# A change to a kernel

A Trainium2 kernel in Tile. Each change is traced through the code before it is run; then its result is given, and at the end why.

## The inputs

From the reference program:

~~~python
D_MODEL = 1024
BATCH = 1
SEQ = 256
DEPTH = 1
HEAD_DIM = 64
N_SWA_HEADS = 8
N_SWA_KV = 2
WINDOW = 128
BLOCK = 128
N_DSA_HEADS = 4
N_IDX_HEADS = 4
IDX_DIM = 64
TOPK_MAX = 256
N_MEM_HEADS = 4
MEM_LEN = 256
N_BRANCH = 3
D_FF = 4 * D_MODEL
ROPE_THETA = 10000.0
EPS = 1e-6
SWA_WIDTH = N_SWA_HEADS * HEAD_DIM
SWA_KV_WIDTH = N_SWA_KV * HEAD_DIM
DSA_WIDTH = N_DSA_HEADS * HEAD_DIM
MEM_WIDTH = N_MEM_HEADS * HEAD_DIM
IN_SPLITS = (SWA_WIDTH, SWA_KV_WIDTH, SWA_KV_WIDTH,
             DSA_WIDTH, HEAD_DIM, HEAD_DIM,
             N_IDX_HEADS * IDX_DIM, IDX_DIM, N_IDX_HEADS,
             MEM_WIDTH, N_BRANCH * D_MODEL)
D_IN = sum(IN_SPLITS)
DEPTH_2 = 2
N_A_LAYERS = DEPTH_2 // 2
N_B_LAYERS = DEPTH_2 - N_A_LAYERS
DN_ALPHA = (2.0 * DEPTH_2) ** 0.25
DN_BETA = (8.0 * DEPTH_2) ** -0.25
LN_EPS = 1e-5
FFN_DIM = int(math.ceil(8 * D_MODEL / 3 / 256)) * 256
SGU_HIDDEN = 4 * D_MODEL
SGU_HALF = SGU_HIDDEN // 2
SGU_GROUPS = 8
SGU_CHUNK = 128
N_HEADS = 16
def setup_inputs(seed=0):
    out = dict(first_inputs(seed))
    for name, value in second_inputs(seed + 1).items():
        if name != "x":
            out[name + "_2"] = value
    return out
def setup_inputs(seed=0):
    import zlib
    import numpy as np
    out = dict(_drawn_inputs(seed))
    spreads = {}
    factors = {'g_mix': 3.291,
     'b_gate': 8.0,
     'sinks': 23.624,
     'g_mem': 8.0,
     'g_mlp': 3.131,
     'g_final': 2.758,
     'rel_table_2': 4.062,
     'sgu_ln_g_2': 8.0,
     'sgu_ln_b_2': 51.02,
     'sgu_b_s_2': 4.737,
     'cmp_b1_2': 22.891}
    for name, (base, spread) in spreads.items():
        noise = np.random.default_rng([zlib.crc32(name.encode()), seed]).standard_normal(out[name].shape)
        drawn = base * np.exp(spread * noise) if base else spread * noise
        out[name] = jnp.asarray(drawn.astype(out[name].dtype))
    for name, factor in factors.items():
        out[name] = (out[name] * factor).astype(out[name].dtype)
    return out
~~~

## The kernel

This version passes the check below. Parts that the changes do not touch are left out, as marked.

~~~python
import math
from contextlib import ExitStack
import numpy as np
import concourse.bass as bass
import concourse.tile as tile
from concourse import mybir
import concourse._compat as _compat
def _quiet(msg, *args, **kwargs):
    pass
_compat.warn_once_per_call_stack = _quiet
_compat.log.warn_once_per_call_stack = _quiet
try:
    bass.log.warn_once_per_call_stack = _quiet
except Exception:
    pass
F32 = mybir.dt.float32
F32R = mybir.dt.float32r
I32 = mybir.dt.int32
AF = mybir.ActivationFunctionType
OP = mybir.AluOpType
AX = mybir.AxisListType
S = 256
D = 1024
KT = 8
EPS = 1e-6
LN_EPS = 1e-5
ALPHA = float(np.float32(4.0 ** 0.25))
BIG = 1e30
REPL = -3e38
RAW = 5
class Null:
    def __getattr__(self, n):
        return self
    def __call__(self, *a, **k):
        return self
    def __getitem__(self, i):
        return self
    def __enter__(self):
        return self
    def __exit__(self, *a):
        return False
def flat(t):
    return t.rearrange("p a b -> p (a b)")
def consts():
    f = np.float32
    p = np.arange(128)[:, None]
    j = np.arange(128)[None, :]
    cols, parts, n = {}, [], 0
    tri = np.where(j <= p, 0.0, BIG)
    upper = np.where(j > p, 0.0, BIG)
    dist = 255 - np.arange(384)
    nf = np.maximum(dist, 1).astype(f)
    large = 16 + (np.log(nf / f(16)) / f(math.log(8)) * f(16)).astype(np.int32)
    bucket = np.where(dist < 16, dist, np.minimum(large, 31))
    hot = np.zeros((128, 384))
    hot[:32] = (np.arange(32)[:, None] == bucket[None, :]) & (dist >= 0)[None, :]
    for name, a in (
        ("ident", p == j),
        ("tril_t", p <= j),
        ("rowok", p <= 96),
        ("swa", np.concatenate([tri, upper, tri], 1)),
        ("causal", np.concatenate([tri, np.zeros((128, 128)), tri], 1)),
        ("inv", np.power(10000.0, -np.arange(32) / 32.0)[None, :].repeat(128, 0)),
        ("hot", hot),
    ):
        cols[name] = (n, n + a.shape[1])
        parts.append(a.astype(f))
        n += a.shape[1]
    return np.ascontiguousarray(np.concatenate(parts, 1)), cols
class Stream:
    def __init__(self, nc, raw, hi, lo, specs, pin):
        self.nc = nc
        self.dry = specs is None
        self.specs = [] if self.dry else specs
        self.i = self.nd = self.np = 0
        self.pin = pin
        self.r, self.t = {}, {}
        self.nr = 0
        if not self.dry:
            self.raw = [raw.tile([128, 1024], F32, name=f"wr{i}") for i in range(RAW)]
            self.bufs = []
            self.add(hi, lo, 6)
    def add(self, hi, lo, n):
        if not self.dry:
            new = []
            for i in range(n):
                k = len(self.bufs) + i
                new.append((hi.tile([128, 1024], F32R, name=f"wh{k}"), lo.tile([128, 1024], F32R, name=f"wl{k}")))
            self.bufs = new + self.bufs
    def load(self):
        ap, a, b = self.specs[self.nd // 2]
        i = self.nd % 2
        r = self.raw[self.nd % RAW][:, :a // 2 * b].rearrange("p (a b) -> p a b", b=b)
        self.nc.sync.dma_start(r, ap[:, i * a // 2:(i + 1) * a // 2])
        self.r[self.nd] = r
        self.nd += 1
    def prep(self):
# ... lines 98 to 102 left out
        for i in range(2):
            v = self.r.pop(2 * self.np + i)
            buf = self.bufs.pop(0)
            self.bufs.append(buf)
            h, l = (x[:, :a // 2 * b].rearrange("p (a b) -> p a b", b=b) for x in buf)
            self.nc.scalar.copy(h, v)
            out.append((v, h, l))
        self.np += 1
        i = self.np - 1
        yield
        self.t[i] = []
        for v, h, l in out:
            self.nc.vector.tensor_sub(l, v, h.bitcast(F32))
            self.t[i].append((h, l))
    def pump(self, ahead=1):
        if self.dry:
            return
        n = len(self.specs)
        while True:
            while self.nd < 2 * n and self.nd - 2 * self.np < RAW:
                self.load()
            if self.np >= min(n, self.i + ahead):
                return
            for _ in self.prep():
                pass
    def get(self, w, r0, nk, c0, c1, pump=True):
        if self.dry:
            ap = w[r0:r0 + nk * 128, c0:c1].rearrange("(k p) n -> p k n", p=128)
            self.specs.append((ap, nk, c1 - c0))
            return [(Null(), Null()), (Null(), Null())]
        self.i += 1
        if pump or self.np < self.i:
            self.pump()
        return self.t.pop(self.i - 1)
class Ker:
    def __init__(self, tc, nc, I, C, ccols, out, specs):
        self.tc, self.nc, self.I, self.C, self.cc, self.out, self.specs = tc, nc, I, C, ccols, out, specs
        self.dry = specs is None
    def pool(self, name, bufs=1, **k):
        return Null() if self.dry else self.tc.tile_pool(name=name, bufs=bufs, **k)
    def run(self, stop=None):
        self.stop = stop
        with ExitStack() as es:
            P = lambda n, b=1, **k: es.enter_context(self.pool(n, b, **k))
# ... lines 147 to 155 left out
    def manual(self, *engines):
        return Null() if self.dry else self.tc.manual_schedule(engines=set(engines))
    def pin(self, i):
        if not self.dry:
            self.tc.keep_in_program_order(i)
    def bank(self, tag="u"):
        return self.ps.tile([128, 512], F32, name=tag, tag=tag)
    def big(self, shape, dt=F32):
        return self.bp.tile(shape, dt, name="big", tag="big")
    def med(self, shape, dt=F32):
        return self.mp.tile(shape, dt, name="med", tag="med")
    def t2(self, shape, dt=F32):
        return self.tp.tile(shape, dt, name="t2", tag="t2")
    def small(self, n=1, name="s"):
        return self.sm.tile([128, n], F32, name=f"{name}{n}", tag=f"{name}{n}")
    def new_xT(self):
        return self.big([128, KT, S], F32R), self.big([128, KT, S], F32R)
    def load_cst(self, names, tile):
        a, b = self.cc[names[0]][0], self.cc[names[-1]][1]
        self.nc.scalar.dma_start(tile[:, :b - a], self.C[:, a:b])
        for n in names:
            self.c[n] = tile[:, self.cc[n][0] - a:self.cc[n][1] - a]
    def cst(self, n):
        return self.c[n]
    def col(self, n, k):
        g, r = self.vec[n]
        return self.vt[g][:, r + k:r + k + 1]
    def dump(self, name, rows):
        if self.stop == name:
            for t in range(2):
                self.nc.sync.dma_start(self.out[0, t * 128:(t + 1) * 128], rows(t))
            return True
    def vectors(self, names, q):
        nc, I = self.nc, self.I
        v = self.med([128, 128])
        r = 0
        g = len(self.vt)
        for n in names:
            ap = I[n]
            ap = ap.rearrange({1: "a -> a", 2: "a b -> (a b)", 3: "a b c -> (a b c)"}[len(ap.shape)])
            m = ap.shape[0] // 128
            q.dma_start(v[r:r + m], ap.rearrange("(r p) -> r p", p=128))
            self.vec[n] = (g, r)
            r += m
        t = self.cp.tile([128, r], F32, name=f"vt{g}")
        self.vt.append(t)
        def put():
            ps = self.bank()
            nc.tensor.transpose(ps[:, :r], v[:r], self.ident[:r, :r])
            nc.scalar.copy(t, ps[:, :r])
        return put
    def mm3(self, out, lh, ll, rh, rl, start, stop, **k):
        mm = self.nc.tensor.matmul
        mm(out, lh, rh, start=start, stop=False, **k)
        mm(out, lh, rl, start=False, stop=False, **k)
        mm(out, ll, rh, start=False, stop=stop, **k)
    def up(self, w, xh, xl, ps):
        for _ in self.up_steps(w, xh, xl, ps):
            pass
    def up_steps(self, w, xh, xl, ps):
        for f in range(2):
            o = ps[:, f * S:(f + 1) * S]
            fs = slice(f * 128, (f + 1) * 128)
            for k in range(KT):
                wh, wl = w[k // 4]
                self.mm3(o, wh[:, k % 4, fs], wl[:, k % 4, fs], xh[:, k], xl[:, k], k == 0, k == KT - 1)
                if k % 4 == 3:
                    yield
    def row(self, ws, xh, xl, out, t):
        ts = slice(t * 128, (t + 1) * 128)
        k = 0
        nk = KT // len(ws)
        for wh, wl in ws:
            for i in range(nk):
                self.mm3(out, xh[:, k, ts], xl[:, k, ts], wh[:, i], wl[:, i], k == 0, k == KT - 1)
                k += 1
    def down(self, w, hh, hl, acc, t, first, last):
        ts = slice(t * 128, (t + 1) * 128)
        mm = self.nc.tensor.matmul
        for k, (wh, wl) in enumerate(w):
            st, en = first and k == 0, last and k == 1
            for a, b, s, e in ((hh, wh, st, False), (hh, wl, False, False), (hl, wh, False, en)):
                for n in range(2):
                    mm(acc[t][n], a[:, k, ts], b[:, 0, n * 512:(n + 1) * 512], start=s, stop=e)
    def down_last(self, ws, hs, acc, t):
        ts = slice(t * 128, (t + 1) * 128)
        for n, c0, c1 in ((0, 0, 512), (1, 0, 512)):
            for i, (w, (hh, hl)) in enumerate(zip(ws, hs)):
                for k, (wh, wl) in enumerate(w):
                    ns = slice(n * 512 + c0, n * 512 + c1)
                    self.mm3(acc[t][n][:, c0:c1], hh[:, k, ts], hl[:, k, ts], wh[:, 0, ns], wl[:, 0, ns], False,
                             i == 1 and k == 1, skip_group_check=c0 > 0)
    def split(self, h, l, x):
        self.nc.scalar.copy(h, x)
        return self.nc.vector.tensor_sub(l, x, h.bitcast(F32))
    def rsqrt(self, nhs, side=iter(())):
        nc = self.nc
        ys = [(nh, self.small(name="nwy"), self.small(name="nwa")) for nh in nhs]
        for nh, y, a in ys:
            nc.vector.tensor_scalar(y.bitcast(I32), nh.bitcast(I32), -0.5, 519526879.0, op0=OP.mult, op1=OP.add)
        for _ in range(3):
            for nh, y, a in ys:
                nc.vector.tensor_scalar(a, y, y, nh, op0=OP.mult, op1=OP.mult)
            next(side, None)
            for nh, y, a in ys:
                nc.vector.tensor_scalar(y, a, 1.5, y, op0=OP.add, op1=OP.mult)
            next(side, None)
        for _ in side:
            pass
        return [y for nh, y, a in ys]
    def rms_rows(self, xs, ns, part=None, pin=False):
        nc = self.nc
        mvs = [self.stats(x, D, part, pin) for x in xs]
        nhs = [self.small(name="nh") for _ in xs]
        for mv, nh in zip(mvs, nhs):
            nc.vector.tensor_scalar(nh, mv[:, 0:1], mv[:, 0:1], mv[:, 1:2], op0=OP.mult, op1=OP.add)
        for nh in nhs:
            nc.vector.tensor_scalar(nh, nh, -0.5, -0.5 * EPS, op0=OP.mult, op1=OP.add)
        for x, n, y in zip(xs, ns, self.rsqrt(nhs)):
            for h in range(2):
                hs = slice(h * 512, (h + 1) * 512)
                nc.vector.tensor_scalar(n[:, hs], x[:, hs], y, None, op0=OP.mult)
    def stats(self, x, width, part=None, pin=False):
        nc = self.nc
        cuts = [0, 512, 768, 1024] if width == D else list(range(0, width + 1, 512))
        m = len(cuts) - 1
        st, mv = self.small(m * 6, "bst"), self.small(2, "bmv")
        for i, (c0, c1) in enumerate(zip(cuts, cuts[1:])):
            if part:
                part(c0, c1)
            b = nc.vector.bn_stats(st[:, 6 * i:6 * i + 6], x[:, c0:c1])
            if pin and i == 0:
                self.pin(b)
        nc.vector.bn_aggr(mv, st)
        return mv
    def ln_rows(self, x, width, part=None):
        nc = self.nc
        mv, nh = self.stats(x, width, part), self.small(name="nh")
        nc.vector.tensor_scalar(nh, mv[:, 1:2], -0.5, -0.5 * LN_EPS, op0=OP.mult, op1=OP.add)
        y, = self.rsqrt([nh])
        for c in range(0, width, 512):
            nc.vector.tensor_scalar(x[:, c:c + 512], x[:, c:c + 512], mv[:, 0:1], y, op0=OP.subtract, op1=OP.mult)
    def norm_T(self, n, t, g, b, x, act=False):
        nc = self.nc
        xh, xl = x
        ts = slice(t * 128, (t + 1) * 128)
        y = self.med([128, KT, 128])
        for h in range(4):
# ... lines 304 to 307 left out
            for j in range(2):
                k = 2 * h + j
                p = ps[:, j * 128:(j + 1) * 128]
                sc = act or h % 2
                if b is None and sc:
                    nc.scalar.activation(y[:, k], p, AF.Copy, scale=g(k))
                elif b is None:
# ... lines 315 to 317 left out
                else:
                    nc.vector.tensor_scalar(y[:, k], p, g(k), b(k), op0=OP.mult, op1=OP.add)
        for h in range(4):
            ks = slice(2 * h, 2 * h + 2)
            end = self.split(xh[:, ks, ts], xl[:, ks, ts], y[:, ks])
        return end
    def weave(self, prev, A, B, nxt):
# ... lines 325 to 342 left out
    def first(self, f, t):
        if self.dry:
            return f(t)
        with self.tc.high_priority(100):
            return f(t)
    def accs(self):
        return [[self.bank("acc") for _ in range(2)] for _ in range(2)]
    def ff(self, x, ups, act, wd, acc, hooks={}):
        nc, W = self.nc, self.W
        xh, xl = x
        n = wd.shape[0] // 256
        m = 2 // len(ups)
        c1 = 256 * m
        def dn(c, pump=True):
            return W.get(wd, c * 256, 2, 0, D, pump)
        nk = KT // m
        ws = [W.get(ups[0], 0, nk, 0, c1)]
        yield
        for u in range(len(ups)):
            for k in range(0, KT, nk):
                if u or k:
                    ws.append(W.get(ups[u], k * 128, nk, 0, c1, False))
        pcs = sum(ws, [])
        np_ = len(pcs) // len(ups)
        rows = []
        for t in range(2):
            ps = self.bank()
            for u in range(len(ups)):
                self.row(pcs[u * np_:(u + 1) * np_], xh, xl, ps[:, u * c1:(u + 1) * c1], t)
            rows.append(ps)
            yield
        W.pump()
        y = [act(ps[:, :c1], ps[:, c1:], 1) for ps in rows]
        q = []
        for i in range(m):
            h, l = self.hl()
            ps = self.bank()
            for f in range(2):
                for t in range(2):
                    o = f * S + t * 128
                    nc.tensor.transpose(ps[:, o:o + 128], y[t][:, (2 * i + f) * 128:(2 * i + f + 1) * 128], self.ident)
            self.split(flat(h), flat(l), ps)
            q.append((h, l))
        for c in range(m, n):
            ws = [W.get(w, 0, KT, c * 256, (c + 1) * 256) for w in ups]
            pss = [self.bank() for _ in ups]
            for w, ps in zip(ws, pss):
                self.up(w, xh, xl, ps)
            yv = act(pss[0], pss[-1], 0)
            h, l = self.hl()
            self.split(flat(h), flat(l), yv)
            q.append((h, l))
            if c in hooks:
                hooks[c]()
            if c < n - 1 or len(q) > 2:
                w = dn(c - m)
                h = q.pop(0)
                for t in range(2):
                    self.down(w, *h, acc, t, c == m, False)
        ws = [dn(n - 2), dn(n - 1)]
        W.pump(2)
        for t in range(2):
            yield
            self.down_last(ws, q, acc, t)
        yield
    def relu2(self, p, _, rows):
        nc = self.nc
        r = self.t2([128, 512], F32)
        y = self.t2([128, 512], F32)
        nc.scalar.activation(r, p, AF.Relu)
        nc.vector.tensor_mul(y, r, r)
        return y
    def swiglu(self, p, p3, rows):
        nc = self.nc
        n = 256 if rows else 512
        r = self.t2([128, 512], F32)
        y = self.t2([128, 512], F32)
        nc.scalar.activation(r[:, :n], p, AF.Silu)
        nc.vector.tensor_mul(y[:, :n], p3, r[:, :n])
        return y[:, :n]
    def hl(self):
        return (self.t2([128, 2, S], F32R), self.t2([128, 2, S], F32R))
    def rope_tables(self, p, pos):
        nc = self.nc
        posf = p.tile([128, 2], F32, name="posf")
        self.pin(nc.vector.tensor_copy(posf, pos))
        r = p.tile([128, 2, 32], F32, name="ang")
        q = p.tile([128, 2, 32], F32, name="angq")
        for t in range(2):
            nc.vector.tensor_scalar(r[:, t], self.cst("inv"), posf[:, t:t + 1], None, op0=OP.mult)
        magic = 12582912.0
        nc.vector.tensor_scalar(q, r, 1.0 / (2 * math.pi), magic, op0=OP.mult, op1=OP.add)
        nc.vector.tensor_scalar(q, q, magic, None, op0=OP.subtract)
        c1 = 6.28125
        c2 = float((np.array(2 * math.pi - c1, np.float32).view(np.int32) & ~np.int32(0xfff)).view(np.float32))
        c3 = float(np.float32(2 * math.pi - c1 - c2))
        for c in (c1, c2, c3):
            nc.vector.scalar_tensor_tensor(r, q, -c, r, op0=OP.mult, op1=OP.add)
        pif = 3.1415925
        nc.vector.tensor_scalar(r, r, pif, -pif, op0=OP.min, op1=OP.max)
        cosT = p.tile([128, 2, 64], F32, name="cosT")
        sinT = p.tile([128, 2, 64], F32, name="sinT")
        nc.scalar.activation(sinT[:, :, 32:64], r, AF.Sin)
        nc.scalar.activation(q, r, AF.Abs)
        nc.vector.tensor_scalar(q, q, -1.0, math.pi / 2, op0=OP.mult, op1=OP.add)
        nc.scalar.activation(cosT[:, :, 0:32], q, AF.Sin)
        nc.vector.tensor_copy(cosT[:, :, 32:64], cosT[:, :, 0:32])
        nc.vector.tensor_scalar(sinT[:, :, 0:32], sinT[:, :, 32:64], -1.0, None, op0=OP.mult)
        return cosT, sinT
    def rope(self, P, c0, nh, out, tmp, o0=0, paired=False):
        nc = self.nc
        n = nh * 64
        for t in range(2):
            x = P[:, t, c0:c0 + n].rearrange("p (h d) -> p h d", d=64)
            if paired:
                v = lambda a: a[:, t, o0:o0 + n].rearrange("p (j h d) -> p h j d", d=64, h=2)
# ... lines 459 to 465 left out
            o, m = v(out), v(tmp)
            lo, hi = slice(0, 32), slice(32, 64)
            nc.vector.tensor_mul(o, x, bc(self.cosT, slice(0, 64)))
            nc.vector.tensor_mul(sub(m, lo), sub(x, hi), bc(self.sinT, lo))
            nc.vector.tensor_mul(sub(m, hi), sub(x, lo), bc(self.sinT, hi))
            nc.vector.tensor_add(out[:, t, o0:o0 + n], out[:, t, o0:o0 + n], tmp[:, t, o0:o0 + n])
    def pair_T(self, src, dst, scale=1.0):
        ps = self.bank()
        for t in range(2):
            self.nc.tensor.transpose(ps[:, t * 128:(t + 1) * 128], src(t), self.ident)
        self.nc.scalar.activation(dst, ps[:, :S], AF.Copy, scale=scale)
    def heads(self, H, nk, score, mask, init, nm, den, vop):
        nc = self.nc
        nb = nk // 128
        G = min(H, 8 // nb)
        po = self.bank("acc")
        for h0 in range(0, H, G):
            PT = self.med([128, 8, 128])
            for h in range(h0, h0 + G):
                ps = self.bank("acc")
                score(h, ps[:, :nk])
                e = self.t2([128, 256], F32)
                m = nm[:, h:h + 1]
                if mask is None:
                    nc.vector.tensor_reduce(m, ps[:, :nk], axis=AX.X, op=OP.min)
                    src = ps[:, :nk]
                else:
                    src = self.t2([128, 256], F32)[:, :nk]
                    nc.vector.tensor_tensor_reduce(src, ps[:, :nk], mask(h), 1.0, init(h), op0=OP.add, op1=OP.min,
                                                   accum_out=m)
                nc.scalar.activation(e[:, :nk], src, AF.Exp, bias=m, scale=-1.0, accum_out=den[:, h:h + 1])
# ... lines 497 to 513 left out
    def attention(self, units, score_bank, pts, side=iter(())):
# ... lines 515 to 517 left out
        for u in units:
            if groups and groups[-1][0][1][0][0] == u[1][0][0] and sum(map(width, groups[-1])) + width(u) <= 512:
                groups[-1].append(u)
            else:
                groups.append([u])
        es, PTs = {}, {}
        def front(i):
            e = es[i] = self.t2([128, 512])
            c = 0
            for score, parts, done in groups[i]:
# ... lines 528 to 530 left out
                for nk, mask, init, nm, den, v, out in parts:
# ... lines 532 to 535 left out
                    else:
                        nc.vector.tensor_tensor_reduce(ej, src, mask, 1.0, init, op0=OP.add, op1=OP.min, accum_out=nm)
                        src = ej
                    nc.scalar.activation(ej, src, AF.Exp, bias=nm, scale=-1.0, accum_out=den)
                    o += nk
                    c += nk
        def middle(i):
            e, pt = es.pop(i), pts[i % 2]
            n = sum(map(width, groups[i]))
            for c in range(0, n, 128):
                nc.tensor.transpose(pt[:, c:c + 128], e[:, c:c + 128], self.ident)
            PT = PTs[i] = self.t2([128, 512])
            if i % 3 == 0:
                nc.vector.tensor_copy(PT[:, :n], pt[:, :n])
            else:
                nc.scalar.copy(PT[:, :n], pt[:, :n])
        def back(i):
            PT = PTs.pop(i)
            c = 0
            for score, parts, done in groups[i]:
                for nk, mask, init, nm, den, v, out in parts:
                    nb = nk // 128
                    for b in range(nb):
                        nc.tensor.matmul(out, PT[:, c:c + 128], v(b), start=b == 0, stop=b == nb - 1)
                        c += 128
                if done:
                    done()
        n = len(groups)
        for i in range(n + 3):
            if i < n:
                front(i)
            if 0 <= i - 2 < n:
                middle(i - 2)
            if 0 <= i - 3 < n:
                back(i - 3)
            next(side, None)
        for _ in side:
            pass
    def scale_heads(self, out, po, f, H):
        v = lambda a: a.rearrange("p (h d) -> p h d", d=64)
        self.nc.vector.tensor_mul(v(out), v(po), f[:, :, None].to_broadcast([128, H, 64]))
    def rows_T(self, rows, t, nt, oh, ol, step=1, tag="acc"):
        nc = self.nc
        ts = slice(t * 128, (t + 1) * 128)
        for j0 in range(0, nt, 4):
            m = min(4, nt - j0)
            ps = self.bank(tag)
            for j in range(m):
                nc.tensor.transpose(ps[:, j * 128:(j + 1) * 128], rows[:, (j0 + j) * 128:(j0 + j + 1) * 128], self.ident)
            v = ps.rearrange("p (j s) -> p j s", s=128)[:, :m, ::step]
            o = oh[:, j0:j0 + m, ts]
            nc.scalar.copy(o, v)
            nc.vector.tensor_sub(ol[:, j0:j0 + m, ts], v, o.bitcast(F32))
    def proj_out(self, wd, h, acc, hooks={}):
        W = self.W
        n = wd.shape[0] // 256
        dn = lambda c: W.get(wd, c * 256, 2, 0, D)
        hs = [h(0), h(1)]
        for c in range(n - 2):
            hs.append(h(c + 2))
            w = dn(c)
            x = hs.pop(0)
            for t in range(2):
                self.down(w, *x, acc, t, c == 0, False)
        ws = [dn(n - 2), dn(n - 1)]
        W.pump(2)
        for t in range(2):
            yield
            self.down_last(ws, hs, acc, t)
        yield
    def blocks(self):
        nc, I = self.nc, self.I
        with ExitStack() as es:
            p = es.enter_context(self.pool("b1"))
            self.tp = es.enter_context(self.pool("t2", 7))
            R, merge = self.mixers(p)
        es = ExitStack()
        with es:
            self.tp = es.enter_context(self.pool("t2", 9))
            self.W.add(es.enter_context(self.pool("whi2")), es.enter_context(self.pool("wlo2")), 2)
            self.p2 = es.enter_context(self.pool("p2"))
            self.chain(R, merge)
    def rms_bound(self, R, acc, g, last):
        nc = self.nc
        X = self.big([128, 2, D])
        xT = self.new_xT()
        n = [X[:, t] if last else self.med([128, D]) for t in range(2)]
        gB = self.bcast(self.I[g] if len(self.I[g].shape) == 2 else self.I[g][None, :], "gB")
        def A(t):
            x = X[:, t]
            def part(c0, c1):
                nc.vector.tensor_add(x[:, c0:c1], acc[t][c0 // 512][:, c0 % 512:(c1 - 1) % 512 + 1], R[:, t, c0:c1])
            mv, nh = self.stats(x, D, part), self.small(name="nh")
            nc.vector.tensor_scalar(nh, mv[:, 0:1], mv[:, 0:1], mv[:, 1:2], op0=OP.mult, op1=OP.add)
            nc.vector.tensor_scalar(nh, nh, -0.5, -0.5 * EPS, op0=OP.mult, op1=OP.add)
            y, = self.rsqrt([nh])
            for cs in self.cuts:
                nc.vector.scalar_tensor_tensor(n[t][:, cs], x[:, cs], y, gB[:, cs], op0=OP.mult, op1=OP.mult)
        def B(t):
            return self.cols(n[t], t, xT)
        return A, B, X, xT
    cuts = [slice(c, c + 256) for c in range(0, D, 256)]
    def cols(self, rows, t, x):
        nc = self.nc
        xh, xl = x
        ts = slice(t * 128, (t + 1) * 128)
        for h in range(4):
            ps = self.bank()
            for j in range(2):
                k = 2 * h + j
                nc.tensor.transpose(ps[:, j * 128:(j + 1) * 128], rows[:, k * 128:(k + 1) * 128], self.ident)
            ks = slice(2 * h, 2 * h + 2)
            end = self.split(xh[:, ks, ts], xl[:, ks, ts], ps[:, :256].rearrange("p (k s) -> p k s", k=2))
        return end
    def bcast(self, row, name):
        n = row.shape[1]
        t = self.med([128, n])
        self.nc.scalar.dma_start(t, row.to_broadcast([128, n]))
        return t
    def halves(self, row, name):
        for h in range(2):
            hs = slice(h * 512, (h + 1) * 512)
            yield hs, self.bcast(row[:, hs], name)
    def ln_bound(self, R, acc, layer, i, scale, last=False):
        nc, I = self.nc, self.I
        X = self.big([128, 2, D])
        xT = None if last else self.new_xT()
        gB, bB = (self.bcast(I[v][layer, i:i + 1], n) for v, n in (("ln_g_2", "gB"), ("ln_b_2", "bB")))
        def A(t):
            x = X[:, t]
            def part(c0, c1):
                nc.vector.scalar_tensor_tensor(x[:, c0:c1], R[:, t, c0:c1], ALPHA / scale,
                                               acc[t][c0 // 512][:, c0 % 512:(c1 - 1) % 512 + 1], op0=OP.mult, op1=OP.add)
            mv, nh, nm = self.stats(x, D, part), self.small(name="nh"), self.small(name="nh")
            nc.vector.tensor_scalar(nm, mv[:, 0:1], -1.0, None, op0=OP.mult)
            nc.vector.tensor_scalar(nh, mv[:, 1:2], -0.5, -0.5 * LN_EPS / scale ** 2, op0=OP.mult, op1=OP.add)
            m = 3 if last else 4
            for cs in self.cuts[:m]:
                nc.scalar.activation(x[:, cs], x[:, cs], AF.Identity, bias=nm)
                nc.gpsimd.tensor_mul(x[:, cs], x[:, cs], gB[:, cs])
            def centre():
                for cs in self.cuts[m:]:
                    nc.vector.scalar_tensor_tensor(x[:, cs], x[:, cs], mv[:, 0:1], gB[:, cs], op0=OP.subtract,
                                                   op1=OP.mult)
                    yield
            y, = self.rsqrt([nh], centre())
            for j, cs in enumerate(self.cuts):
                if last and (t == 0 or j >= 3):
                    nc.scalar.activation(x[:, cs], x[:, cs], AF.Copy, scale=y)
                    nc.gpsimd.tensor_add(x[:, cs], x[:, cs], bB[:, cs])
                else:
                    nc.vector.scalar_tensor_tensor(x[:, cs], x[:, cs], y, bB[:, cs], op0=OP.mult, op1=OP.add)
                if last and j % 2:
                    hs = slice(j * 256 - 256, j * 256 + 256)
                    nc.sync.dma_start(self.out[0, t * 128:(t + 1) * 128, hs], x[:, hs])
        def B(t):
            if not last:
                return self.cols(X[:, t], t, xT)
        return A, B, X, xT
    def ffn(self, x, layer, i, acc, hooks={}):
        I = self.I
        return self.ff(x, [I["ffn_w1_2"][layer, i], I["ffn_w3_2"][layer, i]], self.swiglu, I["ffn_w2_2"][layer, i],
                       acc, hooks)
    def chain(self, R, merge):
        I = self.I
        acc = self.accs()
        s = self.proj_out(I["w_out"][0], merge, acc)
        next(s)
        def step(s, bound, make):
            A, B, X, x = bound
            acc = self.accs() if make else None
            nxt = make(x, acc) if make else None
            self.weave(s, A, B, nxt)
            return nxt, X, x, acc
        s, X, x, acc = step(s, self.rms_bound(R, acc, "g_mlp", False), lambda x, acc: self.ff(
            x, [I["w_mlp_in"][0]], self.relu2, I["w_mlp_out"][0], acc))
        if self.dump("x1", lambda t: X[:, t]):
            return
        s, X, x, acc = step(s, self.rms_bound(X, acc, "g_final", True), lambda x, acc: self.ffn(x, 0, 0, acc))
        if self.dump("ab1", lambda t: X[:, t]):
            return
        s, X, x, acc = step(s, self.ln_bound(X, acc, 0, 0, 0.5), lambda x, acc: self.sgu(x, acc))
        if self.dump("ah0", lambda t: X[:, t]):
            return
        s, X, x, acc = step(s, self.ln_bound(X, acc, 0, 1, 1.0), lambda x, acc: self.ffn(x, 0, 1, acc))
        if self.dump("ah1", lambda t: X[:, t]):
            return
        s, X, x, acc = step(s, self.ln_bound(X, acc, 0, 2, 0.5), lambda x, acc: self.kv_ffn(x, acc))
        if self.dump("ah2", lambda t: X[:, t]):
            return
        s, X, x, acc = step(s, self.ln_bound(X, acc, 1, 0, 0.5), lambda x, acc: self.nsa(x, acc))
        if self.dump("ah3", lambda t: X[:, t]):
            return
        s, X, x, acc = step(s, self.ln_bound(X, acc, 1, 1, 1.0), lambda x, acc: self.ffn(x, 1, 1, acc))
        if self.dump("ah4", lambda t: X[:, t]):
            return
        step(s, self.ln_bound(X, acc, 1, 2, 0.5, True), None)
    def sgu(self, x, acc):
        nc, I, W = self.nc, self.I, self.W
        w_in = I["sgu_w_in_2"][0]
        H = 2048
        v = [self.big([128, H]) for _ in range(2)]
        def vrow(ws, j, t):
            ps = self.bank()
            self.row(ws, *x, ps, t)
            nc.scalar.activation(v[t][:, j * 512:(j + 1) * 512], ps, AF.Gelu)
        def vw(j):
            c = H + j * 512
            return W.get(w_in, 0, 4, c, c + 512) + W.get(w_in, 512, 4, c, c + 512)
        ws = W.get(w_in, 0, 4, H, H + 512)
        yield
        ws = ws + W.get(w_in, 512, 4, H, H + 512, False)
        for t in range(2):
            vrow(ws, 0, t)
            yield
        W.pump()
        wT = self.med([128, 8, 128])
        ws = self.med([128, 8, 128])
# ... lines 754 to 768 left out
        for i in range(4):
            hs = slice(i * 512, (i + 1) * 512)
            gV, bV = self.bcast(I["sgu_ln_g_2"][:, hs], "gB"), self.bcast(I["sgu_ln_b_2"][:, hs], "bB")
            for t in range(2):
                nc.vector.tensor_mul(v[t][:, hs], v[t][:, hs], gV)
                nc.vector.tensor_add(v[t][:, hs], v[t][:, hs], bV)
        u = [self.big([128, KT, S]) for _ in range(2)]
        for c in range(8):
# ... lines 777 to 780 left out
        def mixed(c):
            ps = self.bank()
            for f in range(2):
                for t in range(2):
                    o = f * S + t * 128
                    nc.tensor.matmul(ps[:, o:o + 128], v[t][:, (2 * c + f) * 128:(2 * c + f + 1) * 128], wT[:, c],
                                     start=True, stop=True)
            y = self.t2([128, 512], F32)
            nc.vector.tensor_add(y.rearrange("p (n t) -> p n t", n=4), ps.rearrange("p (n t) -> p n t", n=4),
                                 bs[:, c:c + 1].to_broadcast([128, 4, 128]))
            nc.vector.tensor_mul(y, y, flat(u[c // 4][:, 2 * (c % 4):2 * (c % 4) + 2]))
            h, l = self.hl()
            self.split(flat(h), flat(l), y)
            return h, l
        yield from self.proj_out(I["sgu_w_out_2"][0], mixed, acc)
    def toeplitz(self):
        nc, I = self.nc, self.I
        rel = self.p2.tile([32, 16], F32, name="rel")
# ... lines 799 to 806 left out
        scr = self.dp.tile([16, 384], F32, name="scr")
        nc.scalar.dma_start(scr, f)
        out = []
        for i in range(2):
            tp = self.big([128, 8, 256])
            if not self.dry:
                src = bass.AP(tensor=scr.tensor, offset=scr.offset + i * 8 * 384, ap=[[1, 128], [384, 8], [1, 256]])
                nc.scalar.dma_start(tp, src)
            out.append(tp)
        return out
    def kv_ffn(self, x, acc):
        nc, I, W = self.nc, self.I, self.W
        kvw = I["kv_w_2"]
        self.v = self.p2.tile([128, 2, 2, 256], F32, name="v")
        ks = self.med([128, 2, 2, 256])
        kvc = self.med([128, 2, 512])
        def row(ws, j, t):
            ps = self.bank()
            self.row(ws, *x, ps, t)
            if j == 0:
                nc.scalar.copy(kvc[:, t], ps)
            else:
                nc.scalar.copy(ks[:, j - 1, t], ps[:, :256])
                nc.scalar.copy(self.v[:, j - 1, t], ps[:, 256:])
        def ld(j):
            return W.get(kvw, 0, 4, j * 512, (j + 1) * 512) + W.get(kvw, 512, 4, j * 512, (j + 1) * 512)
        ws = W.get(kvw, 0, 4, 0, 512)
        yield
        ws = ws + W.get(kvw, 512, 4, 0, 512, False)
# ... lines 836 to 845 left out
        pe = self.p2.tile([128, 2, 16], F32, name="pe")
# ... lines 847 to 859 left out
        def keys():
            for slot in (2, 4):
                def put(a, ps):
                    o = (slice(None), slice(2 * a, 2 * a + 2), slot // 2 - 1)
                    self.split(self.kh[o], self.kl[o], ps)
# ... lines 865 to 870 left out
            self.w2 = self.p2.tile([128, 2, 2, 64], F32, name="w2")
            self.w2d = self.p2.tile([128, 2, 2, 64], F32, name="w2d")
# ... lines 873 to 877 left out
        def windows(slot):
            T = self.med([128, 4, S])
            def put(a, ps):
                gs = slice(2 * a, 2 * a + 2)
                nc.scalar.copy(T[:64, gs], ps[:64])
                nc.vector.tensor_copy(T[64:, gs, :S - 1], ps[64:, :, 1:])
# ... lines 884 to 893 left out
        def compress():
            hid = []
            for s in range(2):
# ... lines 897 to 907 left out
                h = self.p2.tile([128, 2, 60], F32, name=f"hid{s}")
# ... lines 909 to 913 left out
            self.kcB = self.p2.tile([128, 4, 2, 16], F32, name="kcB")
# ... lines 915 to 927 left out
            self.vc = self.p2.tile([128, 4, 4, 64], F32, name="vc")
# ... lines 929 to 941 left out
    def nsa(self, x, acc):
        nc, I, W = self.nc, self.I, self.W
        wq = I["nsa_w_qg_2"][0]
        qT = self.big([128, KT, S])
        tp = self.toeplitz()
        ws = W.get(wq, 0, 4, 0, 512)
        yield
        ws = ws + W.get(wq, 512, 4, 0, 512, False)
# ... lines 950 to 960 left out
        def stack(t, g):
            if (t, g) not in qs:
                Q = qs[t, g] = self.t2([128, 4, 128], F32R)
                for e in range(2):
                    a, q = hb(e), qT[hb(e), 2 * g:2 * g + 2, t * 128:(t + 1) * 128]
                    nc.scalar.copy(Q[a, 2 * e:2 * e + 2], q)
                    nc.gpsimd.tensor_sub(Q[hb(1 - e), 2 * e:2 * e + 2], q, Q[a, 2 * e:2 * e + 2].bitcast(F32))
        def put(f, ps):
            nc.scalar.activation(flat(qT[:, f:f + 2]).rearrange("p (a s) -> p a s", s=128),
                                 ps.rearrange("p (a s) -> p a s", s=128)[:, :, ::-1], AF.Copy, scale=-0.125)
        ws = W.get(wq, 0, KT, 1024, 1072)
        gn = self.p2.tile([48, 2, 128], F32, name="gn")
        ga = self.p2.tile([128, 2, 48], F32, name="ga")
# ... lines 974 to 985 left out
        ws = W.get(wq, 0, KT, 512, 768)
# ... lines 987 to 997 left out
        ec = [self.p2.tile([128, 16, 32], F32, name=f"ec{t}") for t in range(2)]
# ... lines 999 to 1039 left out
        def side():
            ws = W.get(wq, 0, KT, 768, 1024)
            ps = self.bank()
            for _ in self.up_steps(ws, *x, ps):
                yield
            put(6, ps)
            stack(0, 2)
            for t in range(2):
                for _ in compressed(t):
                    yield
# ... lines 1050 to 1052 left out
        for (t, g), nxt in zip(order, order[1:] + [None]):
# ... lines 1054 to 1072 left out
            for h in range(4):
                def score(ps, t=t, g=g, h=h, nk=nk, nxt=nxt):
                    if h == 0:
                        stack(t, g)
                    if h == 2 and nxt and nxt != (0, 2):
                        stack(*nxt)
                    a, j = hb(h), 2 * (h % 2) + h // 2
                    Q = qs[t, g]
                    o = ps[:, :2 * nk].rearrange("p (b s) -> p b s", b=2)
                    nc.tensor.matmul(o, Q[:, j], self.kh[:, g, :, :nk], start=True, stop=False)
                    nc.tensor.matmul(o, Q[a, j], self.kl[a, g, :, :nk], start=False, stop=True)
# ... lines 1084 to 1090 left out
    def mixers(self, p):
        nc, I, W = self.nc, self.I, self.W
        w_in, wm = I["w_in"][0], I["w_mem_kv"][0]
        sl = lambda t: slice(t * 128, (t + 1) * 128)
        R = self.big([128, 2, D])
# ... lines 1096 to 1098 left out
        self.load_cst(names, self.cp.tile([128, 257], F32, name="cst"))
# ... lines 1100 to 1105 left out
        self.load_cst(("swa", "causal", "inv"), p.tile([128, 800], F32, name="cstp"))
        pos = p.tile([128, 2], I32, name="pos")
# ... lines 1108 to 1112 left out
        PI = self.med([128, 2, 452])
        ps = [self.bank("acc") for _ in range(2)]
        def half(ws, j, t):
            for i in range(4):
                wh, wl = ws[i // 2]
                k = 4 * j + i
                self.mm3(ps[t][:, :452], x[0][:, k, sl(t)], x[1][:, k, sl(t)], wh[:, i % 2], wl[:, i % 2], k == 0, k == 7)
# ... lines 1120 to 1139 left out
        sink = p.tile([128, 8], F32, name="sink")
        nc.scalar.dma_start(sink, I["sinks"].to_broadcast([128, 8]))
        nsink = p.tile([128, 8], F32, name="nsink")
        self.pin(nc.vector.tensor_scalar(nsink, sink, -1.0, None, op0=OP.mult))
        self.cosT, self.sinT = self.rope_tables(p, pos)
        def rowproj(w, c0, c1, x, P):
            if c1 - c0 > 256:
                ws = W.get(w, 0, 4, c0, c1) + W.get(w, 512, 4, c0, c1)
            else:
                ws = W.get(w, 0, KT, c0, c1)
            for t in range(2):
                ps = self.bank()
                self.row(ws, *x, ps[:, :c1 - c0], t)
                nc.scalar.copy(P[:, t], ps[:, :c1 - c0])
# ... lines 1154 to 1174 left out
        vd = p.tile([128, 2, 64], F32, name="vd")
        nc.scalar.copy(vd, PI[:, :, 64:128])
        dup = p.tile([128, 2, 2, 64], F32, name="kidup")
        nc.scalar.copy(dup, Ri[:, :, None, 256:320].to_broadcast([128, 2, 2, 64]))
        wi = p.tile([128, 2, 4], F32, name="wi")
        nc.vector.tensor_scalar(wi, PI[:, :, 448:452], 1.0 / 16, None, op0=OP.mult)
        kd = p.tile([128, 2, 64], F32, name="kd")
        self.rope(PI, 0, 1, kd, self.med([128, 2, 64]))
        dup2 = p.tile([128, 2, 2, 64], F32, name="kddup")
        nc.scalar.copy(dup2, kd[:, :, None, :].to_broadcast([128, 2, 2, 64]))
        gates(2)
        qiT = p.tile([128, 2, S], F32, name="qiT")
        kiT = p.tile([128, S], F32, name="kiT")
        kdT = p.tile([128, S], F32, name="kdT")
# ... lines 1189 to 1192 left out
        PQ = self.med([128, 2, 512])
# ... lines 1194 to 1196 left out
        isc = p.tile([128, 384], F32, name="isc")
        madd = p.tile([128, 384], F32, name="madd")
        TK = [(0, 0, 128), (1, 128, 256)]
        for t, o, nk in TK:
            os_ = slice(o, o + nk)
            for h in range(4):
                b = 64 * (h % 2)
                ps = self.bank()
                nc.tensor.matmul(ps[:, :nk], qiT[b:b + 64, h // 2, sl(t)], kiT[b:b + 64, :nk], start=True, stop=True)
                rl = self.t2([128, 256], F32)
                nc.scalar.activation(rl[:, :nk], ps[:, :nk], AF.Relu)
                if h == 0:
                    nc.vector.tensor_scalar(isc[:, os_], rl[:, :nk], wi[:, t, h:h + 1], None, op0=OP.mult)
                else:
                    nc.vector.scalar_tensor_tensor(isc[:, os_], rl[:, :nk], wi[:, t, h:h + 1], isc[:, os_],
                                                   op0=OP.mult, op1=OP.add)
            nc.vector.tensor_sub(isc[:, os_], isc[:, os_], self.cst("causal")[:, os_])
        nm = [self.med([128, D]) for _ in range(2)]
        self.rms_rows([mem[:, t] for t in range(2)], nm, None, True)
        PM = self.med([128, 2, 512])
# ... lines 1217 to 1222 left out
        vs = p.tile([128, 2, 128], F32, name="vs")
# ... lines 1224 to 1226 left out
        mkT = p.tile([128, 2, S], F32, name="mkT")
        qmT = p.tile([128, 2, S], F32, name="qmT")
        mv = p.tile([128, 2, S], F32, name="mv")
# ... lines 1230 to 1237 left out
        ksT = p.tile([128, S], F32, name="ksT")
# ... lines 1239 to 1243 left out
        qdT = p.tile([128, 2, S], F32, name="qdT")
        for j in range(2):
            self.pair_T(lambda t: Rd[:, t, j * 128:(j + 1) * 128], qdT[:, j], -0.125)
        def topk():
            for r in range(8):
                for t, o, nk in TK:
                    os_ = slice(o, o + nk)
                    m8 = self.small(8, "m")
                    nc.vector.max(m8, isc[:, os_])
# ... lines 1253 to 1255 left out
            for t, o, nk in TK:
                os_ = slice(o, o + nk)
                nc.vector.tensor_scalar(madd[:, os_], isc[:, os_], -2e38, BIG, op0=OP.is_gt, op1=OP.mult)
                nc.vector.tensor_add(madd[:, os_], madd[:, os_], self.cst("causal")[:, os_])
        tk = topk()
        def side():
            for j in range(16):
                if j * 10 // 16 > (j - 1) * 10 // 16 or j == 0:
                    gates(1)
                next(tk, None)
                yield
        banks = [self.bank("acc") for _ in range(4)]
        units, outs, cnt = [], [], [0]
        def attend(H, TKs, qk, vop, mask, init, oh, ol, sinks=None):
            for t, o, nk in TKs:
# ... lines 1271 to 1273 left out
                def done(t=t, nm=nm, den=den, po=po):
                    if sinks is not None:
                        e = self.small(8, "es")
                        nc.vector.tensor_add(e, nm, sinks)
                        nc.scalar.activation(e, e, AF.Exp)
                        nc.vector.tensor_add(den, den, e)
                    rc = self.small(8, "rc")
                    nc.vector.reciprocal(rc[:, :H], den[:, :H])
                    o_rows = self.t2([128, 512], F32)
                    self.scale_heads(o_rows[:, :H * 64], po[:, :H * 64], rc[:, :H], H)
                    self.rows_T(o_rows, t, H // 2, oh, ol, 1, "u")
                for h in range(H):
                    def score(ps, h=h, t=t, nk=nk):
                        q, k = qk(h, t)
                        nc.tensor.matmul(ps[:, :nk], q, k[:, :nk], start=True, stop=True)
                    part = (nk, None if mask is None else mask[:, o:o + nk], init(h), nm[:, h:h + 1], den[:, h:h + 1],
                            lambda b, h=h: vop(h, b), po[:, h * 64:(h + 1) * 64])
                    units.append((score, [part], done if h == H - 1 else None))
        oh, ol = [self.med([128, 4, S], F32R) for _ in range(2)], [self.med([128, 4, S], F32R) for _ in range(2)]
        attend(8, TK, lambda h, t: (qsT[64 * (h // 4):64 * (h // 4) + 64, h % 4, sl(t)],
# ... lines 1294 to 1300 left out
               lambda h, b: vd[:, b], madd, lambda h: BIG, oh[1][:, 0:2], ol[1][:, 0:2])
        self.attention(units, self.bank, banks[2:], side())
        def merge(c):
            y = None
            fs = slice(2 * c, 2 * c + 2)
            for br, (wp, nk, k0) in enumerate((("w_proj_swa", 4, 0), ("w_proj_dsa", 2, 0), ("w_proj_mem", 2, 2))):
                h, l = oh[min(br, 1)], ol[min(br, 1)]
                g = flat(gate[br][:, fs])
                self.pin(nc.scalar.activation(g, g, AF.Sigmoid))
                w = W.get(I[wp][0], 0, nk, c * 256, (c + 1) * 256)
                ps = self.bank()
                for f in range(2):
                    cs = slice(f * 128, (f + 1) * 128)
                    for k in range(nk):
                        wh, wl = w[k * 2 // nk]
                        i = k % (nk // 2)
                        self.mm3(ps[:, f * S:(f + 1) * S], wh[:, i, cs], wl[:, i, cs], h[:, k0 + k], l[:, k0 + k],
                                 k == 0, k == nk - 1)
                v = self.t2([128, 512], F32)
                nc.vector.tensor_mul(v, ps, g)
                if br:
                    nc.gpsimd.tensor_add(v, v, y)
                y = v
            h, l = self.hl()
            self.split(flat(h), flat(l), y)
            return h, l
        return R, merge
_INS = ['x', 'mem', 'positions', 'g_mix', 'w_in', 'b_gate', 'sinks', 'g_mem', 'w_mem_kv', 'w_proj_swa', 'w_proj_dsa',
        'w_proj_mem', 'w_out', 'g_mlp', 'w_mlp_in', 'w_mlp_out', 'g_final', 'rel_table_2', 'ln_g_2', 'ln_b_2',
        'ffn_w1_2', 'ffn_w3_2', 'ffn_w2_2', 'sgu_w_in_2', 'sgu_ln_g_2', 'sgu_ln_b_2', 'sgu_w_s_2', 'sgu_b_s_2',
        'sgu_w_out_2', 'kv_w_2', 'cmp_pe_2', 'cmp_w1_2', 'cmp_b1_2', 'cmp_w2_2', 'nsa_w_qg_2', 'nsa_w_o_2']
def program(nc, arrays, stop=None):
    aps = {}
    for name, a in arrays.items():
        aps[name] = nc.dram_tensor(f"in_{name}_dram", a.shape, mybir.dt.from_np(a.dtype), kind="ExternalInput").ap()
    out = nc.dram_tensor("out_0_dram", (1, S, D), F32, kind="ExternalOutput").ap()
    _, cols = consts()
    C = aps.pop("consts")
    specs = Ker(Null(), Null(), aps, C, cols, out, None).run(stop)
    with tile.TileContext(nc) as tc:
        Ker(tc, nc, aps, C, cols, out, specs).run(stop)
def kernel(**inputs):
    import concourse.bacc as bacc
    from concourse.bass_utils import run_bass_kernel_spmd
    arrays = {n: np.ascontiguousarray(inputs[n]) for n in _INS}
    arrays["consts"] = consts()[0]
    nc = bacc.Bacc("TRN2", target_bir_lowering=False, num_devices=1)
    program(nc, arrays)
    r = run_bass_kernel_spmd(nc, [{f"in_{n}_dram": a for n, a in arrays.items()}], core_ids=[0])
    return r.results[0]["out_0_dram"]
~~~

## The check

Each version is built for the chip and then run in the instruction-level simulator with its race detector on. The run must end, and the outputs must be finite and agree with the reference within bounds. A version can fail by a data race, a semaphore race, a deadlock, NaN or inf, wrong values, a read of memory that it has not written, or a refusal by the build. The simulator fills memory that was never written with NaN and refuses most reads of bytes that still belong to an earlier tile. Tile gives a tile its slot at its first write; tiles of one tag take their slots in the order in which the code first writes them, while other ready work may be reordered; a deadlock over slots is found when the kernel is built.

## Change 1, to the kernel above

~~~diff
--- before.py
+++ after.py
@@ -28,6 +28,7 @@
 BIG = 1e30
 REPL = -3e38
 RAW = 5
+LAST = 3
 class Null:
     def __getattr__(self, n):
         return self
@@ -239,12 +240,15 @@
                     mm(acc[t][n], a[:, k, ts], b[:, 0, n * 512:(n + 1) * 512], start=s, stop=e)
     def down_last(self, ws, hs, acc, t):
         ts = slice(t * 128, (t + 1) * 128)
-        for n, c0, c1 in ((0, 0, 512), (1, 0, 512)):
-            for i, (w, (hh, hl)) in enumerate(zip(ws, hs)):
+        m = len(ws) - 2
+        for w, (hh, hl) in zip(ws[:m], hs):
+            self.down(w, hh, hl, acc, t, False, False)
+        for n in range(2):
+            ns = slice(n * 512, (n + 1) * 512)
+            for i, (w, (hh, hl)) in enumerate(zip(ws[m:], hs[m:])):
                 for k, (wh, wl) in enumerate(w):
-                    ns = slice(n * 512 + c0, n * 512 + c1)
-                    self.mm3(acc[t][n][:, c0:c1], hh[:, k, ts], hl[:, k, ts], wh[:, 0, ns], wl[:, 0, ns], False,
-                             i == 1 and k == 1, skip_group_check=c0 > 0)
+                    self.mm3(acc[t][n], hh[:, k, ts], hl[:, k, ts], wh[:, 0, ns], wl[:, 0, ns], False,
+                             i == 1 and k == 1)
     def split(self, h, l, x):
         self.nc.scalar.copy(h, x)
         return self.nc.vector.tensor_sub(l, x, h.bitcast(F32))
@@ -394,12 +398,12 @@
             q.append((h, l))
             if c in hooks:
                 hooks[c]()
-            if c < n - 1 or len(q) > 2:
+            if len(q) > LAST:
                 w = dn(c - m)
                 h = q.pop(0)
                 for t in range(2):
                     self.down(w, *h, acc, t, c == m, False)
-        ws = [dn(n - 2), dn(n - 1)]
+        ws = [dn(c) for c in range(n - LAST, n)]
         W.pump(2)
         for t in range(2):
             yield
@@ -586,18 +590,19 @@
             o = oh[:, j0:j0 + m, ts]
             nc.scalar.copy(o, v)
             nc.vector.tensor_sub(ol[:, j0:j0 + m, ts], v, o.bitcast(F32))
-    def proj_out(self, wd, h, acc, hooks={}):
+    def proj_out(self, wd, h, acc, ahead=3):
         W = self.W
         n = wd.shape[0] // 256
         dn = lambda c: W.get(wd, c * 256, 2, 0, D)
-        hs = [h(0), h(1)]
-        for c in range(n - 2):
-            hs.append(h(c + 2))
+        hs = [h(i) for i in range(ahead)]
+        for c in range(n - LAST):
+            if c + ahead < n:
+                hs.append(h(c + ahead))
             w = dn(c)
             x = hs.pop(0)
             for t in range(2):
                 self.down(w, *x, acc, t, c == 0, False)
-        ws = [dn(n - 2), dn(n - 1)]
+        ws = [dn(c) for c in range(n - LAST, n)]
         W.pump(2)
         for t in range(2):
             yield
@@ -611,8 +616,8 @@
             R, merge = self.mixers(p)
         es = ExitStack()
         with es:
-            self.tp = es.enter_context(self.pool("t2", 9))
-            self.W.add(es.enter_context(self.pool("whi2")), es.enter_context(self.pool("wlo2")), 2)
+            self.tp = es.enter_context(self.pool("t2", 11))
+            self.W.add(es.enter_context(self.pool("whi2")), es.enter_context(self.pool("wlo2")), 3)
             self.p2 = es.enter_context(self.pool("p2"))
             self.chain(R, merge)
     def rms_bound(self, R, acc, g, last):
@@ -699,7 +704,7 @@
     def chain(self, R, merge):
         I = self.I
         acc = self.accs()
-        s = self.proj_out(I["w_out"][0], merge, acc)
+        s = self.proj_out(I["w_out"][0], merge, acc, 4)
         next(s)
         def step(s, bound, make):
             A, B, X, x = bound
@@ -1319,7 +1324,7 @@
                 v = self.t2([128, 512], F32)
                 nc.vector.tensor_mul(v, ps, g)
                 if br:
-                    nc.gpsimd.tensor_add(v, v, y)
+                    nc.vector.tensor_add(v, v, y)
                 y = v
             h, l = self.hl()
             self.split(flat(h), flat(l), y)
@@ -1344,7 +1349,7 @@
     from concourse.bass_utils import run_bass_kernel_spmd
     arrays = {n: np.ascontiguousarray(inputs[n]) for n in _INS}
     arrays["consts"] = consts()[0]
-    nc = bacc.Bacc("TRN2", target_bir_lowering=False, num_devices=1)
+    nc = bacc.Bacc("TRN2", target_bir_lowering=False, num_devices=1, dynamic_dma_scratch_size=1024)
     program(nc, arrays)
     r = run_bass_kernel_spmd(nc, [{f"in_{n}_dram": a for n, a in arrays.items()}], core_ids=[0])
     return r.results[0]["out_0_dram"]
~~~

### Trace

1. The diff in order.
 - `LAST = 3` is a new module constant.
 - `down_last` sends all but the last two `ws` through `self.down(..., False, False)`, then runs `mm3` over full 512-column banks of the "acc" tag. `skip_group_check` goes.
 - `ff` pops `q` only when `len(q) > LAST`. The tail list becomes three `dn` loads.
 - `proj_out` takes `ahead` in place of `hooks`, loops over `range(n - LAST)` and ends with three loads.
 - `blocks` raises tag "t2" from 9 to 11 slots and the split-weight buffer pairs added from 2 to 3.
 - `chain` passes `ahead` of 4 for `w_out`.
 - `merge` moves one add from GpSimd to VectorE.
 - `Bacc` gets `dynamic_dma_scratch_size=1024`.

2. `down_last`. With three entries, `m = len(ws) - 2` is 1. `zip(ws[:m], hs)` pairs `ws[0]` with `hs[0]`, and `ws[m:]`, `hs[m:]` pair the other two. `stop` is set at `i == 1 and k == 1`, the last product of each bank. The removed `skip_group_check=c0 > 0` was always False because both tuples had c0 = 0. The pairing closes as long as callers supply three matching `hs`.

3. `ff` for the swiglu layers: is each popped h multiplied by its own rows of `wd`? FFN_DIM is 11 * 256 = 2816, so n = 11. Two `ups` give m = 1.
 - Before the loop, `q` holds chunk 0.
 - c = 1: length 2. c = 2: length 3. Neither exceeds 3, so nothing pops.
 - c = 3: length 4. `w = dn(c - m)` loads chunk 2, while `q.pop(0)` returns the h of chunk 0.
 - c = 6: `dn(5)` meets h of chunk 3.
 - c = 10: `dn(9)` meets h of chunk 7.
 - The tail loads `dn(8)`, `dn(9)`, `dn(10)` for h chunks 8, 9, 10.
 Weight chunks 0 and 1 are never used, and 8 and 9 are used twice. The old condition kept two entries at the pop when m = 1, so c - m named the popped chunk; that correspondence is gone.

4. The relu2 layer: D_FF = 4096 gives n = 16, and one `up` gives m = 2. `q` starts with chunks 0 and 1. At c = 2 the length is 3, no pop. At c = 3 it is 4: `dn(1)` is loaded and h of chunk 0 is popped. At c = 15, `dn(13)` meets h of chunk 12. Every loop product is off by one chunk. Shapes agree everywhere, so no shape check would object.

5. Does the accumulation still start? The call is `self.down(w, *h, acc, t, c == m, False)`. The first pop is at c = 3 for both m = 1 and m = 2, where `c == m` is False. `st = first and k == 0` is therefore False on every trip, and `down_last` passes False as well. No matmul into these acc banks carries `start`. The Trainium skill's PSUM page says a matmul without `first_mm` adds where the written bit is set and overwrites where it is clear, and that the bits stay set until another `first_mm`. The "acc" banks were used earlier by other groups, so old sums can be added in. Whether the simulator's ownership check or a group check objects to this is not shown by the printed lines.

6. `proj_out` indices. For `w_out`, n = 4, so `range(1)`: `hs` holds h 0 to 3, c = 0 finds c + 4 not below 4, `dn(0)` meets h 0 with `start` True, and the tail pairs chunks 1 to 3 properly. For `sgu_w_out_2`, n = 8 and ahead 3: c = 0 appends h 3 and uses `dn(0)`; c = 2 appends h 5; c = 4 appends h 7 and uses `dn(4)`; the tail has h 5 to 7 with `dn(5)` to `dn(7)`. These indices close. The call site in `nsa` is in left-out lines.

7. Do the weight buffers survive the tail? The first `add` makes 6 pairs, the second 3, so 9. Each spec takes two through `buf = self.bufs.pop(0)` and `self.bufs.append(buf)`. After the third tail `get`, with `self.i = i`, specs i-3, i-2 and i-1 are held in `ws`. `W.pump(2)` then runs until `self.np >= i + 2`, by which specs i and i+1 are prepared too. Five specs are ten buffers. The tenth piece rotates onto the first half of spec i-3, which is `ws[0][0]`.

8. Is that overwrite ordered ahead of the read? The pump stands before `yield` and `self.down_last(...)` in the code, so `self.nc.scalar.copy(h, v)` and the following `tensor_sub` write that buffer first in program order. Tile orders the later matmul after these writes, which is no race: the matmul simply reads the next spec's weights. The old tail held two specs plus two ahead, exactly eight of eight buffers. After `w_out`, the next specs are `w_mlp_in` pieces of 2 * 512 = 1024 columns, so the whole piece of `w_out` chunk 1 is replaced. This already corrupts the first boundary, with finite data.

9. Slots of "t2": can the longer queue deadlock? In `ff` three pairs take 6, `r` and `y` 2, the new pair 2: 10 of 11. In `merge`, three earlier pairs take 6, and `v`, `y` and the new pair fit beside them. Eleven suffice on the printed lines.

10. Space: two "t2" slots of 2048 bytes add 4 KiB, one hi and lo pair of 4096 bytes each adds 8 KiB, 12 KiB in all. The SBUF page puts the descriptor scratch at 16 KiB; at 1024 bytes, 15 KiB is released. Growth is covered. The printed DMAs issue from sync or scalar queues, so descriptor scratch for GpSimd is not needed by them.

11. `merge` add: `nc.vector.tensor_add(v, v, y)` takes three SBUF operands, all starting at partition 0, legal for VectorE; Tile supplies the waits between it and its VectorE neighbour `tensor_mul(v, ps, g)`.

12. Ranking. The chunk mismatch in `ff` and the overwritten `ws[0][0]` are certain on every schedule and give finite wrong sums. The missing `start` adds older sums on top; it might instead be refused by a check of stale bytes or of accumulation groups, which the lines do not settle. The forecast is a finished run whose output is far from the reference.

Verdict before the run: it gives wrong values (chance of passing: 2 in 100).

### Result

The version read memory that it had not written, or went out of bounds.

~~~text
RuntimeError: Attempt to read data for psum tensor acc_2410 (id: 118) accessed memory that's potentially conflicting with
  - acc_2009 (line 163, 
~~~

## Trying a fix

Step 5: without `start`, acc_2410 (id 118) adds onto bytes of acc_2009, made at line 163 in `bank`; the message is cut. The repair needs `LAST` for `m` in both places (steps 3, 4), plus the tenth pair of steps 7 and 8, paid for by two raw tiles.

~~~diff
--- before.py
+++ after.py
@@ -28,5 +28,5 @@
 BIG = 1e30
 REPL = -3e38
-RAW = 5
+RAW = 3
 LAST = 3
 class Null:
@@ -400,8 +400,8 @@
                 hooks[c]()
             if len(q) > LAST:
-                w = dn(c - m)
+                w = dn(c - LAST)
                 h = q.pop(0)
                 for t in range(2):
-                    self.down(w, *h, acc, t, c == m, False)
+                    self.down(w, *h, acc, t, c == LAST, False)
         ws = [dn(c) for c in range(n - LAST, n)]
         W.pump(2)
@@ -618,5 +618,5 @@
         with es:
             self.tp = es.enter_context(self.pool("t2", 11))
-            self.W.add(es.enter_context(self.pool("whi2")), es.enter_context(self.pool("wlo2")), 3)
+            self.W.add(es.enter_context(self.pool("whi2")), es.enter_context(self.pool("wlo2")), 4)
             self.p2 = es.enter_context(self.pool("p2"))
             self.chain(R, merge)
~~~

The first pop, at c = 3, now multiplies chunk 0 with `start`, and the tail continues at n - 3. Ten pairs hold three tail specs and two ahead. The extra pair's 8 KiB equals the two raw tiles removed, so the space total is unchanged. Three raw tiles still hold the two pieces of one spec plus one. The left-out lines of `weave`, `prep` and `nsa` remain a risk. A pass is likely. Chance of passing: 85 in 100.

The patched version gave wrong values.

~~~text
output 0 (1, 256, 1024): relative error 5.576e-01 (under 2e-2 is asked for); farthest at (0, 119, 712): -2.0115785598754883 for 1.1343728303909302
~~~

### A second try, on top of the first

The first message is gone, so its `start` repair held. The first try's other part fell short. The new message gives only a relative error of 5.576e-01 against 2e-2. On the printed lines chunks, `start` and ten pairs close, so `RAW = 3` is the likely fault: `load` places a piece at `self.nd % RAW` without testing for free room; only `pump` tests. A left-out direct call that loads four or five pieces ahead would then replace an unread piece. Five raw tiles with nine pairs is the space that already built. Nine pairs hold four specs, not the five of a three-spec tail with two ahead. The repair keeps the three-chunk queue but multiplies chunk n - 3 before `W.pump(2)`, leaving two specs for `down_last`.

~~~diff
--- before.py
+++ after.py
@@ -28,5 +28,5 @@
 BIG = 1e30
 REPL = -3e38
-RAW = 3
+RAW = 5
 LAST = 3
 class Null:
@@ -404,5 +404,8 @@
                 for t in range(2):
                     self.down(w, *h, acc, t, c == LAST, False)
-        ws = [dn(c) for c in range(n - LAST, n)]
+        w, h = dn(n - LAST), q.pop(0)
+        for t in range(2):
+            self.down(w, *h, acc, t, False, False)
+        ws = [dn(n - 2), dn(n - 1)]
         W.pump(2)
         for t in range(2):
@@ -596,5 +599,5 @@
         dn = lambda c: W.get(wd, c * 256, 2, 0, D)
         hs = [h(i) for i in range(ahead)]
-        for c in range(n - LAST):
+        for c in range(n - 2):
             if c + ahead < n:
                 hs.append(h(c + ahead))
@@ -603,5 +606,5 @@
             for t in range(2):
                 self.down(w, *x, acc, t, c == 0, False)
-        ws = [dn(c) for c in range(n - LAST, n)]
+        ws = [dn(n - 2), dn(n - 1)]
         W.pump(2)
         for t in range(2):
@@ -618,5 +621,5 @@
         with es:
             self.tp = es.enter_context(self.pool("t2", 11))
-            self.W.add(es.enter_context(self.pool("whi2")), es.enter_context(self.pool("wlo2")), 4)
+            self.W.add(es.enter_context(self.pool("whi2")), es.enter_context(self.pool("wlo2")), 3)
             self.p2 = es.enter_context(self.pool("p2"))
             self.chain(R, merge)
~~~

At the tail two specs held and two ahead take eight of nine pairs, as in the passing kernel with eight. In `ff` the loop pops n - 3 chunks, the added lines one, and two remain. In `proj_out` the pops run to n - 3 and two remain for either `ahead`. The space total is that of the version that built. The risk is that the wrong values come from a left-out line instead, such as the `nsa` call. A pass is likely. Chance of passing: 82 in 100.

The patched version passed the check.

The run confirms the two `ff` hunks and the two-spec tail together (the patched version was not run on a chip). The missing `start` and the chunk mismatch are cured. Blaming `RAW = 3` for the wrong values guesses at left-out lines: raw tiles, pairs and tail all changed at once. The patch gives up the third tail spec: where two specs reach `down_last`, its new `self.down` loop runs on nothing.

## Why change 1 failed

An accumulation needs a starting matmul in its bank, or a bank that was zeroed first. A matmul with `start=False` may add to the bank, so it reads it, and the check refuses most reads of bytes that still belong to an earlier tile. Before the change, `if c < n - 1 or len(q) > 2:` popped at c = m for both layer kinds, so `c == m` was True on the first product, and `dn(c - m)` named the popped chunk. That the reader is the first `down` matmul of the relu2 `ff` is likely.

The wrong values after the first try show another fault, whose line the runs do not isolate. It may be that try's own and no fault of change 1, since `RAW = 3` stood only there. If `RAW = 3` is the cause, the rule behind it is that a raw tile may be loaded again once its piece has been read; `pump` keeps to it, and left-out lines would have to break it.

A chip would be harmed by the missing `start`: the PSUM page says a matmul without `first_mm` accumulates wherever the bit is set, and earlier groups set it.

The trace in hindsight. Step 5 found the missing `start`; step 12 misranked it. Step 5 ended that the ownership check "is not shown by the printed lines", and step 12 forecast a finished run. But the check's own text says the simulator "refuses most reads of bytes that still belong to an earlier tile", and `self.bank("acc")` reuses slots of one tag, so an accumulating first matmul is such a read. That stops the run before any output is compared.

Steps 3 and 4 hold: the chunk mismatch is real, and `dn(c - LAST)` removes it. Steps 7 and 8 also recount correctly on the printed lines: nine buffer pairs against ten pieces, the tenth on `ws[0][0]`. The effect of that overwrite alone was not run. In the patched version the products of chunk n - 3 come before `W.pump(2)`, so the two specs left in `ws` and two ahead take eight of the nine pairs.

To carry over. When a change delays the first trip of an accumulation loop, check that the flag for `start` is still true on the first product issued into each bank; where none is true and nothing has zeroed the bank first, expect the simulator to refuse the read of the reused PSUM bank before any values are compared.
